# A change to a kernel

A Trainium2 kernel in Tile. Each change is traced through the code before it is run; then its result is given, and at the end why.

## The inputs

From the reference program:

~~~python
D_MODEL = 1024
BATCH = 1
SEQ = 1024
DEPTH = 2
DEC_BATCH = 1
DEC_SEQ = 32
PAST_LEN = 256
CHUNK = 64
N_MIXERS = 2
N_SGU_LAYERS = (DEPTH + 1) // 2
N_POOL_LAYERS = DEPTH // 2
D_SGU = 2 * D_MODEL
SGU_GROUPS = 8
SGU_GROUP_DIM = D_SGU // SGU_GROUPS
SGU_LEN = 128
POOL_WINDOWS = (2, 4, 8, 16)
POOL_GROUPS = len(POOL_WINDOWS)
POOL_GROUP_DIM = D_MODEL // POOL_GROUPS
POOL_MAX_W = max(POOL_WINDOWS)
POOL_STATE = POOL_MAX_W - 1
D_FF = 4 * D_MODEL
N_MOD = 6
EPS = 1e-6
kernel_name = "hybrid_sgu_pool_stream_encoder_step"
_drawn_inputs = setup_inputs
def setup_inputs(seed: int = 0) -> dict:
    key = jax.random.key(seed)
    ks = jax.random.split(key, 20)
    f32 = jnp.float32
    nrm = lambda k, shape, s=1.0: (jax.random.normal(k, shape, f32) * s)
    return {
        "x_prompt": nrm(ks[0], (BATCH, SEQ, D_MODEL)),
        "x_sample": nrm(ks[1], (DEC_BATCH, DEC_SEQ, D_MODEL)),
        "cache_pool": nrm(ks[2], (N_POOL_LAYERS, DEC_BATCH, POOL_STATE, D_MODEL)),
        "c_prompt": nrm(ks[3], (BATCH, D_MODEL)),
        "c_sample": nrm(ks[4], (DEC_BATCH, D_MODEL)),
        "g_norm": 1.0 + nrm(ks[5], (DEPTH, 4, D_MODEL), 0.05),
        "w_ada": nrm(ks[6], (DEPTH, D_MODEL, N_MOD * D_MODEL), 0.5 * D_MODEL ** -0.5),
        "b_ada": nrm(ks[7], (DEPTH, N_MOD * D_MODEL), 0.02),
        "sgu_w_in": nrm(ks[8], (N_SGU_LAYERS, D_MODEL, 2 * D_SGU), D_MODEL ** -0.5),
        "sgu_g_v": 1.0 + nrm(ks[9], (N_SGU_LAYERS, D_SGU), 0.05),
        "sgu_w_s": nrm(ks[10], (N_SGU_LAYERS, SGU_GROUPS, SGU_LEN, SGU_LEN), SGU_LEN ** -0.5),
        "sgu_b_s": 1.0 + nrm(ks[11], (N_SGU_LAYERS, SGU_GROUPS, SGU_LEN), 0.1),
        "sgu_w_out": nrm(ks[12], (N_SGU_LAYERS, D_SGU, D_MODEL), D_SGU ** -0.5),
        "pool_w_grp": nrm(ks[13], (N_POOL_LAYERS, POOL_GROUPS, POOL_GROUP_DIM, POOL_GROUP_DIM), POOL_GROUP_DIM ** -0.5),
        "pool_scale": 1.0 + nrm(ks[14], (N_POOL_LAYERS, D_MODEL), 0.1),
        "ffn_w_up": nrm(ks[15], (DEPTH, D_MODEL, D_FF), D_MODEL ** -0.5),
        "ffn_w_down": nrm(ks[16], (DEPTH, D_FF, D_MODEL), D_FF ** -0.5),
    }
def setup_inputs(seed=0):
    import zlib
    import numpy as np
    out = dict(_drawn_inputs(seed))
    spreads = {}
    factors = {}
    for name, (base, spread) in spreads.items():
        noise = np.random.default_rng([zlib.crc32(name.encode()), seed]).standard_normal(out[name].shape)
        drawn = base * np.exp(spread * noise) if base else spread * noise
        out[name] = __import__('jax').numpy.asarray(drawn.astype(out[name].dtype))
    for name, factor in factors.items():
        out[name] = (out[name] * factor).astype(out[name].dtype)
    return out
~~~

## The kernel

This version passes the check below. Parts that the changes do not touch are left out, as marked.

~~~python
from collections import deque
from contextlib import ExitStack
import concourse.bass as bass
import concourse.tile as tile
from concourse import mybir
from concourse.masks import make_identity
from concourse._compat import with_exitstack
F32 = mybir.dt.float32
F32R = mybir.dt.float32r
AF = mybir.ActivationFunctionType
ALU = mybir.AluOpType
AX = mybir.AxisListType
P = 128
D = 1024
KB = D // P
SEQ = 1024
DEC = 32
SGU = 2048
FF = 4096
EPS = 1e-6
HALO = 16
NV = 2
TILES = [(0, 384, 0), (384, 384, 0), (768, 256, DEC)]
NT = len(TILES)
W_SLOTS = 16
RAW_SLOTS = 3
WINDOWS = (2, 4, 8, 16)
# ... lines 28 to 53 left out
):
    nc = tc.nc
    act = nc.scalar.activation
    mm = nc.tensor.matmul
    time = {"pe": 0.0, "dve": 0.0}
    def tick(us):
        time["pe"] += us
        time["dve"] = max(time["dve"], time["pe"] - 4.0)
    def on_dve(op, fixed, rate):
        def run(out, *args, **kw):
            n = 1
            for k in out.shape[1:]:
                n *= k
            time["dve"] += fixed + n / rate
            return op(out, *args, **kw)
        return run
    tt = on_dve(nc.vector.tensor_tensor, 0.16, 930.0)
    stt = on_dve(nc.vector.scalar_tensor_tensor, 0.16, 840.0)
    ts = on_dve(nc.vector.tensor_scalar, 0.1, 930.0)
    def pool(name, **kw):
        return ctx.enter_context(tc.tile_pool(name=name, bufs=1, reuse_waits="tile", **kw))
    const = pool("const")
    work = pool("work")
# ... lines 77 to 83 left out
    hh = [None] * NT
    hl = [None] * NT
# ... lines 86 to 95 left out
    vecs = [
        (const if i == 1 else small).tile([P, sum(k for _, k in parts)], F32, name=f"vec{i}")
        for i, parts in enumerate(rows)
    ]
    acc = [const.tile([P, KB, HALO + n], F32, name=f"acc{t}") for t, n in enumerate(ncol)]
    xd = [dram.tile([P, KB, n], F32, name=f"xd{t}") for t, n in enumerate(ncol)]
    vd = dram.tile([SEQ + DEC, SGU], F32, name="vd")
    LAST = [(0, 0, P), (P, 0, P), (ncol[-1] - P, P - DEC, DEC)]
    xsd = dram.tile([DEC, KB, P // DEC, ncol[-1]], F32, name="xsd")
    ident = const.tile([P, P], F32, name="ident")
    make_identity(nc, ident)
    onesr = const.tile([P, P], F32R, name="ones")
    one = work.tile([P, 384], F32, tag="c", bufs=3, name="one")
    nc.vector.memset(one[:, :P], 1.0)
    nc.vector.tensor_copy(onesr, one[:, :P])
    ones = onesr.bitcast(F32)
    squares = small.tile([P, DEC], F32, name="squares")
# ... lines 113 to 119 left out
    inv = small.tile([P, 16], F32, name="inv")
    epsT = small.tile([P, 1], F32, name="eps")
    nc.vector.memset(epsT, EPS * D / P)
    for i in range(16):
        nc.vector.memset(inv[:, i : i + 1], 1.0 / (i + 1))
    def A(t, kb, c0=0, w=None):
        w = ncol[t] - c0 if w is None else w
        return acc[t][:, kb, HALO + c0 : HALO + c0 + w]
    def room(part, t, name, dtype=F32):
        return work.tile([P, KB, ncol[t]], dtype, tag=f"h{part}{t}", bufs=1, name=name)
    def ps_up(name):
        return psum.tile([P, 512], F32, tag="pu", bufs=2, name=name)
    def ps_dn(name):
        return psum.tile([P, 512], F32, tag="pd", bufs=3, name=name)
    def ps_ms(name):
        return psum.tile([P, 512], F32, tag="pm", bufs=3, name=name)
    def t_m(name):
        return work.tile([P, 384], F32, tag="m", bufs=3, name=name)
    def t_c(name):
        return work.tile([P, 384], F32, tag="c", bufs=3, name=name)
    def t_st(name):
        return small.tile([P, 4], F32, tag="st", bufs=6, name=name)
    def t_x(name, shape):
        return small.tile(shape, F32, tag="x3", bufs=3, name=name)
    def t_raw(name):
        return work.tile([P, 1024], F32, tag="raw", bufs=RAW_SLOTS, name=name)
    vec_rows = [t_m(f"row{i}") for i in range(3)]
    def load_vectors(i, part):
        at = sum(k for _, k in rows[i][: part.start])
        for ap, k in rows[i][part]:
            nc.scalar.dma_start(vec_rows[i][at : at + k, :P], ap)
            at += k
    csil = small.tile([P, KB, NV], F32, name="csil")
    csil32 = work.tile([P, NV, 256], F32, tag="aa", bufs=2, name="csil32").rearrange(
        "p v (k m) -> p (v k) m", m=32
    )[:, 0:KB, :]
    def turn_conditions():
        raw = vec_rows[2]
        nc.vector.memset(csil32, 0.0)
        act(out=raw[0:16, P : 2 * P], in_=raw[0:16, :P], func=AF.Silu)
        act(out=raw[0:16, 2 * P : 2 * P + 1], in_=epsT[0:16, :], func=AF.Sqrt)
        pt = ps_ms("csilT")
        nc.tensor.transpose(pt[:, 0:16], raw[0:16, P : 2 * P], ident[0:16, 0:16])
        nc.vector.tensor_copy(csil, pt[:, 0:16].rearrange("p (v k) -> p k v", v=NV))
        nc.vector.tensor_copy(csil32[:, :, 0:NV], csil)
    def turn_vectors():
        for raw, v in zip(vec_rows, vecs):
            n = v.shape[1]
            pt = ps_ms("rowT")
            nc.tensor.transpose(pt[:, :n], raw[:n, :P], ident[:n, :n])
            nc.vector.tensor_copy(v, pt[:, :n])
    gT = vecs[0]
    bT = vecs[1]
    pscale = vecs[2][:, 16:24]
    gvT = vecs[2][:, 24:40]
    def g_of(l, f):
        return gT[:, (l * 4 + f) * 8 : (l * 4 + f) * 8 + 8]
    ssx = small.tile([P, 9], F32, name="ssx")
    nc.vector.memset(ssx, 1.0)
    shift = small.tile([P, 2, 2, KB, NV], F32, name="shift")
    coef = small.tile([P, 2, 4, NV, KB], F32, name="coef")
    stream = []
    witem = {}
    def add_w(key, ap, shape):
        stream.append(("w", key, ap, shape))
    def add_ada(l, j):
        sl, q = j // 2, j % 2
        ada_last[(l, sl)] = len(stream)
        stream.append(
            (
                "ada",
                (l, sl, q),
                w_ada[l][q * 512 : (q + 1) * 512, sl * 256 : (sl + 1) * 256].rearrange(
                    "(k p) f -> p k f", p=P
                ),
                (4, 256),
            )
        )
    ada_last = {}
    def add_wide(l, j):
        sl, q = j // 4, j % 4
# ... lines 201 to 211 left out
    def add_x(b):
        if b < 8:
            ap = x_prompt[0, b * P : (b + 1) * P, :]
        else:
            ap = x_sample[0]
        stream.append(("x", b, ap, None))
    def v_item(p, q):
        return (
            ("v", p, q),
            sgu_w_in[0][q * 256 : (q + 1) * 256, SGU + p * 512 : SGU + (p + 1) * 512].rearrange(
                "(k p) f -> p k f", p=P
            ),
            (2, 512),
        )
    def w_vpiece(p):
        for q in range(4):
            add_w(*v_item(p, q))
    def w_groups(n):
        gs, _ = mixes[n]
# ... lines 231 to 248 left out
        l, c, _ = passes[n]
# ... lines 250 to 273 left out
    def some_ada(n):
        for _ in range(min(n, len(rest))):
            add, l, j = rest.pop(0)
            add(l, j)
    for b in range(3):
        add_x(b)
    for q in range(4):
# ... lines 281 to 283 left out
        if q == 0:
            for b in range(3, 6):
                add_x(b)
    first_ada = len(stream)
    for b in range(6, 9):
        add_x(b)
# ... lines 290 to 312 left out
    raws = {}
    loads = {}
    state = {"issued": 0, "next": 0, "raw": 0, "used": 0, "folds": 0}
    deferred = []
    def in_raw(k):
        kind, key = stream[k][:2]
        return kind != "x" and not (kind == "ada" and k < first_ada)
# ... lines 320 to 326 left out
    def issue():
        while state["issued"] < len(stream):
            k = state["issued"]
            kind, key, ap, shape = stream[k]
            if in_raw(k):
                if state["raw"] == RAW_SLOTS:
                    return
                state["raw"] += 1
                r = t_raw(f"raw{k}")
            elif kind == "x":
                r = x_rows[key // 3][:, key % 3] if key < 8 else junk[:, :, P : 2 * P]
            else:
                r = work.tile([P, 1024], F32, tag="W", bufs=W_SLOTS, name=f"raw{k}")
            if kind == "x":
                nr = P if key < 8 else DEC
                i = (nc.scalar if key == 2 else nc.sync).dma_start(
                    r[:nr], ap.rearrange("t (k n) -> t k n", n=P)
                )
            else:
                i = nc.sync.dma_start(r.rearrange("p (a b) -> p a b", a=shape[0]), ap)
            raws[k] = r
            loads[key] = i.ins
            state["issued"] += 1
    def do_w(key, r):
        wh = work.tile([P, 1024], F32R, tag="W", bufs=W_SLOTS, name="wh_" + "_".join(map(str, key)))
        wl = work.tile([P, 1024], F32R, tag="W", bufs=W_SLOTS, name="wl_" + "_".join(map(str, key)))
        act(out=wh, in_=r, func=AF.Copy)
        witem[key] = (wh, wl)
        if key == ("v", 0, 0):
            late_lo.append(lambda: tt(out=wl, in0=r, in1=wh.bitcast(F32), op=ALU.subtract))
        else:
            tt(out=wl, in0=r, in1=wh.bitcast(F32), op=ALU.subtract)
    late_lo = []
    ada_acc = {}
    def ada_finish(l, which, k0, view):
        nk = view.shape[1]
        b = bT[:, l * 48 + which * 8 + k0 : l * 48 + which * 8 + k0 + nk]
        b = b.unsqueeze(2).broadcast_to([P, nk, NV])
        if which in (0, 3):
            tt(out=shift[:, l, which // 3, k0 : k0 + nk, :], in0=view, in1=b, op=ALU.add)
            return
        cf = {1: 0, 2: 1, 4: 2, 5: 3}[which]
        c = coef[:, l, cf, :, k0 : k0 + nk]
        tt(out=c.rearrange("p v k -> p k v"), in0=view, in1=b, op=ALU.add)
        stt(
            out=c,
            in0=c,
            scalar=1.0 if cf in (0, 2) else 0.0,
            in1=g_of(l, cf)[:, k0 : k0 + nk].unsqueeze(1).broadcast_to([P, NV, nk]),
            op0=ALU.add,
            op1=ALU.mult,
        )
    def gather(name, parts):
        pa = ps_ms(name)
        for a, x in enumerate(parts):
            n = x.shape[1] * x.shape[2]
            mm(
                pa[32 * a : 32 * a + 32, :n].rearrange("p (i j) -> p i j", i=x.shape[1]),
                squares,
                x,
                start=True,
                stop=True,
                tile_position=(0, 32 * a),
                skip_group_check=True,
            )
        return pa
    pe_folds = []
    def do_ada_pe(l, sl, q, r):
        if q == 0:
            ada_acc[0] = ps_ms(f"ada{l}_{sl}")
        pa = ada_acc[0]
        for c in range(4):
            mm(
                pa[32 * c : 32 * c + 32, :256],
                csil32[:, 4 * q + c, :],
                r[:, c * 256 : (c + 1) * 256],
                start=q == 0,
                stop=q == 1,
                tile_position=(0, 32 * c),
                skip_group_check=True,
            )
        if q == 0:
            return
        s = t_m(f"adas{l}_{sl}")
        nc.vector.transpose(out=s[:, :256], in_=pa[:, :256])
        def fold():
            x = s[:, :256].rearrange("p (h a j) -> p a h j", h=2, a=4)
            pb = gather(f"adat{l}_{sl}", [x[:, a, :, 0:NV] for a in range(4)])
            ada_finish(
                l, sl // 4, 2 * (sl % 4), pb[:, : 2 * NV].rearrange("p (k v) -> p k v", v=NV)
            )
        pe_folds.append(fold)
    def do_ada(l, sl, q, r, w):
        nq = w // 128
        if q == 0:
            aas = [
                work.tile([P, 512], F32, tag="aa", bufs=2, name=f"aa{l}_{sl}_{w}_{i}")
                for i in range(nq // 2)
            ]
            ada_acc[0] = [aas[v * nq // 4][:, v * w % 512 :][:, :w] for v in range(NV)]
            ada_acc["tiles"] = aas
        aa = ada_acc[0]
        for c in range(8 // nq):
            for v in range(NV):
                x = r[:, c * w : (c + 1) * w]
                k = csil[:, 8 // nq * q + c, v : v + 1]
                if q == 0 and c == 0:
                    ts(aa[v], x, k, None, op0=ALU.mult)
                else:
                    stt(out=aa[v], in0=x, scalar=k, in1=aa[v], op0=ALU.mult, op1=ALU.add)
        if q < nq - 1:
            return
        ns = D // w
        i = sl % ns
        which = sl // ns
        if i == 0:
            ada_acc["sums"] = small.tile([P, NV, DEC], F32, tag="sums", bufs=2, name=f"sums{l}_{which}")
        sums = ada_acc["sums"]
        for j, x in enumerate(ada_acc["tiles"]):
            time["dve"] += 0.1 + 512 / 930.0
            nc.vector.transpose(out=r[:, j * 512 : (j + 1) * 512], in_=x)
        nb = w // DEC
        time["dve"] += 0.1 + 2 * w / 930.0
        nc.vector.tensor_reduce(
            out=sums[:, :, i * nb : (i + 1) * nb],
            in_=r[:, : 2 * w].rearrange("p (v b j) -> p v b j", v=NV, j=DEC),
            op=ALU.add,
            axis=AX.X,
        )
        if i < ns - 1:
            return
        state["folds"] += 1
        def fold():
            state["folds"] -= 1
            x = sums.rearrange("p v (k a) -> p a v k", a=4)
            pa = gather(f"ada{l}_{which}", [x[:, a] for a in range(4)])
            ada_finish(l, which, 0, pa[:, : NV * KB].rearrange("p (v k) -> p k v", v=NV))
        defer(fold, fold_lag[0])
    fold_lag = [3.0]
    def defer(step, us=None):
        at = 0.0 if us is None else max(time["pe"], time["dve"]) + us
        deferred.append((at, step))
    def run_deferred(force=False):
        n = len(deferred)
        while n > 0 and (force or deferred[0][0] <= time["pe"]):
            deferred.pop(0)[1]()
            n -= 1
    def x_squares(b, r):
        nr = P if b < 8 else DEC
        act(
            out=junk[:nr, :, :P],
            in_=r[:nr],
            func=AF.Square,
            accum_out=ssx[:nr, b : b + 1],
        )
    def x_turn(b, r):
        t = min(b // 3, 2)
        c0 = (b - 3 * t) * P
        nr = P if b < 8 else DEC
        for half in range(2):
            pt = ps_ms(f"xT{b}_{half}")
            for i in range(4):
                k = half * 4 + i
                nc.tensor.transpose(
                    pt[:, i * nr : (i + 1) * nr], r[:nr, k, :], ident[:nr, :nr]
                )
            dst = acc[t][:, half * 4 : half * 4 + 4, HALO + c0 : HALO + c0 + nr]
            src = pt[:, : 4 * nr].rearrange("p (a b) -> p a b", a=4)
            if half == 0 or t == 0:
                nc.vector.tensor_copy(dst, src)
            else:
                act(out=dst, in_=src, func=AF.Copy)
    x_turns = deque()
    def do_x(b, r):
        x_squares(b, r)
        if b < 3:
            x_turn(b, r)
        else:
            x_turns.append(lambda: x_turn(b, r))
    def stream_ready():
        k = state["next"]
        if k >= len(stream):
            return False
        if stream[k][0] == "w":
            i = wpos[stream[k][1]] - W_SLOTS // 2
            return i < 0 or worder[i] in wdone
        return True
    def stream_step():
        k = state["next"]
        kind, key, ap, shape = stream[k]
        issue()
        run_deferred(force=folds_hold(kind, key))
        r = raws.pop(k)
        if kind == "w":
            do_w(key, r)
        elif kind == "wide":
            do_ada(*key, r, 512)
        elif kind == "ada":
            if k < first_ada:
                do_ada_pe(*key, r)
            else:
                do_ada(*key, r, 256)
        else:
            do_x(key, r)
        state["next"] += 1
        if in_raw(k):
            state["raw"] -= 1
        issue()
    def folds_hold(kind, key):
        if kind not in ("ada", "wide"):
            return False
        ns = 4 if kind == "ada" else 2
        return key[2] == 0 and key[1] % ns == 0 and state["folds"] > 1
    def stream_waits():
        kind, key = stream[state["next"]][:2]
        if kind == "w":
            return bool(fillers) and wpos[key] > state["used"] + 5 and time["dve"] > time["pe"] + 1.0
        if folds_hold(kind, key):
            return True
        return kind in ("ada", "wide") and time["dve"] > time["pe"] + 0.5
    def need_w(key):
        state["used"] = max(state["used"], wpos[key])
        while key not in witem:
            assert stream_ready(), key
            stream_step()
        return witem[key]
    def need_ada(l, which):
        k = max(ada_last[(l, which * 4 + i)] for i in range(4))
        while state["next"] <= k:
            assert stream_ready()
            stream_step()
        run_deferred(True)
        run_deferred(True)
    def w_finish(key):
        wdone.add(key)
# ... lines 562 to 565 left out
        def open_(f):
            return force or gates.get(f[0], 0.0) <= time["pe"]
# ... lines 568 to 586 left out
    def weave(streams=1):
        if streams:
            n = 0
            run_deferred()
            while n < streams and stream_ready() and not stream_waits():
                stream_step()
                n += 1
        while time["dve"] < time["pe"] and fillers:
            if not pull():
                break
    def finish(tag):
        while any(f[0] == tag for f in fillers):
            pull(True)
    def spread(t, ss, tag, out, dg):
        npr, nsm = TILES[t][1], TILES[t][2]
        blk = [(c * P, P) for c in range(npr // P)] + ([(npr, nsm)] if nsm else [])
        nb = len(blk)
        ms, r0, q = t_st(f"ms_{tag}"), t_st(f"r0_{tag}"), t_st(f"q_{tag}")
        ts(ms[:, :nb], ss[:, :nb], 1.0 / D, EPS, op0=ALU.mult, op1=ALU.add)
        act(out=r0[:, :nb], in_=ms[:, :nb], func=AF.Sqrt)
        nc.vector.reciprocal(out=r0[:, :nb], in_=r0[:, :nb])
        tt(out=q[:, :nb], in0=r0[:, :nb], in1=r0[:, :nb], op=ALU.mult)
        stt(out=q[:, :nb], in0=q[:, :nb], scalar=-0.5, in1=ms[:, :nb], op0=ALU.mult, op1=ALU.mult)
        stt(out=r0[:, :nb], in0=q[:, :nb], scalar=1.5, in1=r0[:, :nb], op0=ALU.add, op1=ALU.mult)
        yield False
        pb = ps_ms(f"pb_{tag}")
        for b, (c0, w) in enumerate(blk):
            act(out=dg[:w, c0 : c0 + w], in_=ident[:w, :w], func=AF.Copy, scale=r0[:w, b : b + 1])
        for b, (c0, w) in enumerate(blk):
# ... lines 616 to 618 left out
    class Stat:
        def __init__(self, t, tag, split=True):
            self.t, self.tag, self.n, self.split = t, tag, ncol[t], split
        def square(self, k, src=None):
# ... lines 623 to 650 left out
            if k + w == KB and self.split:
                self.parts = [
                    work.tile([P, 384], F32R, tag=g, bufs=3, name=f"s{g}_{self.tag}") for g in "cm"
# ... lines 654 to 664 left out
        def finish(self, out):
# ... lines 666 to 672 left out
            r = work.tile([P, 384], F32, tag="rr", bufs=2, name=f"r_{self.tag}")[:, :n]
# ... lines 674 to 679 left out
            yield False
    def residual(st, l, cf, tag, out, store=True, stat=True):
        t = st.t
        n = ncol[t]
        xos = {}
        def load(k2):
            xos[k2] = t_x(f"xo_{tag}_{k2}", [P, 2, n])
            nc.sync.dma_start(xos[k2], xd[t][:, 2 * k2 : 2 * k2 + 2, :])
        got = []
# ... lines 689 to 691 left out
        for half in range(2):
# ... lines 693 to 714 left out
        out.append(st2)
    def modulate(st, l, cf, sh, keep=False):
        t = st.t
        got = []
        yield from st.finish(got)
        yield from apply(t, l, cf, sh, got[0])
    def apply(t, l, cf, sh, r, keep=False):
        hh[t] = room("h", t, f"hh{l}_{cf}_{t}", F32R)
        hl[t] = room("l", t, f"hl{l}_{cf}_{t}", F32R)
# ... lines 724 to 726 left out
        for part in parts:
# ... lines 728 to 752 left out
            yield False
    def first_norm(t):
        n = ncol[t]
        nb = 3
        cp = t_c(f"r_h0_{t}")
        got = []
        yield from spread(t, ssx[:, 3 * t : 3 * t + nb], f"h0_{t}", got, cp)
        act(out=cp[:, :n], in_=got[0][:, :n], func=AF.Copy)
        yield "statistics"
        yield from apply(t, 0, 0, 0, cp, keep=True)
    def products(ps, n, terms):
        last = len(terms) - 1
        tick(3 * len(terms) * (0.004 + n / 2265.0))
        for i, (wh, wl, rh, rl) in enumerate(terms):
            mm(ps[:, :n], wh, rh, start=i == 0, stop=False)
            mm(ps[:, :n], wh, rl, start=False, stop=False)
            mm(ps[:, :n], wl, rh, start=False, stop=i == last)
    ssqv = small.tile([P, 9, 4], F32, name="ssqv")
# ... lines 771 to 793 left out
    def v_end(ps, p, b):
        m = P if b < 8 else DEC
        vt = t_x(f"vt{p}_{b}", [P, 512])
        z = ps
        if b == 8:
            act(out=vt[:m, :], in_=ps[m : 2 * m, :], func=AF.Copy)
            tt(out=vt[:m, :], in0=vt[:m, :], in1=ps[:m, :], op=ALU.add)
            z = vt
        act(out=vt[:m, :], in_=z[:m, :], func=AF.Gelu_apprx_tanh)
        act(out=ps[:m, :], in_=vt[:m, :], func=AF.Square, accum_out=ssqv[:m, b, p : p + 1])
        nc.sync.dma_start(vd[b * P : b * P + m, p * 512 : (p + 1) * 512], vt[:m, :])
    def statistics(h):
        while next(h) != "statistics":
            pass
    def stream_to(kind, key):
        k = max(i for i, s in enumerate(stream) if s[0] == kind and s[1] == key)
        while state["next"] <= k:
            stream_step()
        run_deferred()
    early_ps = [(ps_dn if b < 3 else ps_up)(f"pv0_{b}") for b in range(5)]
    h0, h1, h2 = (first_norm(t) for t in range(NT))
    def early_mm(bs, q):
        wh, wl = witem[("v", 0, q)]
        for second in (False, True):
            for b in bs:
                t, c0 = b // 3, b % 3 * P
                tick(0.46 if second else 0.92)
                for k in range(2):
                    kb = 2 * q + k
                    a_h, a_l = hh[t][:, kb, c0 : c0 + P], hl[t][:, kb, c0 : c0 + P]
                    w = slice(k * 512, k * 512 + 512)
                    for a in (a_h,) if second else (a_h, a_l):
                        mm(
                            early_ps[b],
                            a,
                            (wl if second else wh)[:, w],
                            start=kb == 0 and a is a_h and not second,
                            stop=kb == KB - 1 and second,
                        )
    def early_end(bs):
        for b in bs:
            v_end(early_ps[b], 0, b)
    def conditions(q):
        stream_to("ada", (0, 4 + q, 1))
        stream_to("ada", (0, q, 1))
        pe_folds.pop(0)()
    with tc.manual_schedule():
        load_vectors(2, slice(0, 2))
        issue()
        load_vectors(2, slice(2, 4))
        load_vectors(0, slice(0, 1))
        load_vectors(1, slice(0, 1))
        turn_conditions()
        stream_to("x", 1)
        turn_vectors()
        stream_to("x", 2)
        next(h0)
        conditions(0)
        statistics(h0)
        stream_to("w", ("v", 0, 0))
        pe_folds.pop(0)()
        for q in range(4):
            next(h0)
            if q == 0:
                late_lo.pop()()
            early_mm((0, 1, 2), q)
            if q == 0:
                stream_to("x", 5)
                next(h1)
                x_turns.popleft()()
                x_turns.popleft()()
                next(h1)
                x_turns.popleft()()
                statistics(h1)
            next(h1)
            if q < 3:
                conditions(q + 1)
                stream_to("w", ("v", 0, q + 1))
                early_mm((3,), q)
                pe_folds.pop(0)()
                early_mm((4,), q)
                if q == 2:
                    stream_to("x", 6)
            else:
                early_mm((3, 4), q)
        stream_to("x", 8)
        while x_turns:
            x_turns.popleft()()
        next(h2)
        ps = ps_ms("pv0_5")
        v_mm(ps, 0, 5, range(KB))
        next(h2)
        early_end((0,))
# ... lines 887 to 894 left out
        for _ in h2:
            pass
    hs = []
    for half in range(2):
        x = work.tile([P, 384], F32R, tag="rr", bufs=2, name=f"hs{half}")[:, : 8 * DEC].rearrange(
# ... lines 900 to 905 left out
    rv = small.tile([P, 9], F32, name="rv")
    rms = small.tile([P, 9, 2], F32, name="rms")
    def v_rms(t):
        c = slice(3 * t, 3 * t + 3)
        x, m, q = rv[:, c], rms[:, c, 0], rms[:, c, 1]
        nc.vector.tensor_reduce(out=x, in_=ssqv[:, c, :], op=ALU.add, axis=AX.X)
        ts(m, x, 1.0 / SGU, EPS, op0=ALU.mult, op1=ALU.add)
        act(out=x, in_=m, func=AF.Sqrt)
        nc.vector.reciprocal(out=x, in_=x)
        tt(out=q, in0=x, in1=x, op=ALU.mult)
        stt(out=q, in0=q, scalar=-0.5, in1=m, op0=ALU.mult, op1=ALU.mult)
        stt(out=x, in0=q, scalar=1.5, in1=x, op0=ALU.add, op1=ALU.mult)
# ... lines 918 to 921 left out
        ps = ps_dn(f"pv{p}_{b}")
# ... lines 923 to 951 left out
    def flush():
        while pending:
            pending.pop(0)()
    def t_hid(kind, name):
        return work.tile([P, 384], F32R, tag="h" + kind, bufs=5, name=name)
    def split(dst_hi, dst_lo, src, n):
        act(out=dst_hi[:, :n], in_=src[:, :n], func=AF.Copy)
        tt(out=dst_lo[:, :n], in0=src[:, :n], in1=dst_hi[:, :n].bitcast(F32), op=ALU.subtract)
    def accumulate(t, d, ps, first):
        n = ncol[t]
        if first:
            act(out=A(t, d), in_=ps[:, :n], func=AF.Copy)
        else:
            tt(out=A(t, d), in0=A(t, d), in1=ps[:, :n], op=ALU.add)
    def up_terms(wkey, t):
        wh, wl = need_w(wkey)
        return [
            (wh[:, k * P : (k + 1) * P], wl[:, k * P : (k + 1) * P], hh[t][:, k, :], hl[t][:, k, :])
            for k in range(KB)
        ]
    sgu_stack = ExitStack()
    sgu = sgu_stack.enter_context(tc.tile_pool(name="sgu", bufs=1, reuse_waits="tile"))
    def sgu_group(g):
        wt = sgu.tile([P, P], F32, tag="wt", bufs=2, name=f"wt{g}")
        nc.sync.dma_start(wt, sgu_w_s[0, g])
        bb = sgu.tile([P, P], F32, tag="bs", bufs=2, name=f"bs{g}")
        nc.scalar.dma_start(bb, sgu_b_s[0, g].partition_broadcast(P))
        def turn():
            pt = ps_ms(f"wsT{g}")
            nc.tensor.transpose(pt[:, :P], wt, ident)
            nc.vector.tensor_copy(wt, pt[:, :P])
            nc.vector.memset(wt[64:P, 0:64], 0.0)
        return wt, bb, [turn]
    def sgu_item(p, t, mix, after):
        gs, tiles = mixes[p]
# ... lines 987 to 992 left out
        def inputs(g):
            vl = vls[g] = t_x(f"vl{g}_{t}", [P, 3, 256])
            nc.sync.dma_start(
                vl[:, :nch, :],
                vd[col0 : col0 + npr, g * 256 : (g + 1) * 256].rearrange("(c p) d -> p c d", p=P),
            )
            if nsm:
                nc.gpsimd.memset(vl[:, nch, :], 0.0)
                nc.sync.dma_start(
                    vl[:nsm, nch, :], vd[SEQ : SEQ + nsm, g * 256 : (g + 1) * 256]
                )
        def factors(g):
            wt, _, turn = mix[g]
            while turn:
                turn.pop()()
            wr = wrs[g] = t_m(f"wr{g}_{t}")
            for c in range(nch):
                b = col0 // P + c
                ts(wr[:, c * P : (c + 1) * P], wt, rv[:, b : b + 1], None, op0=ALU.mult)
            if nsm:
                nc.vector.memset(wr[:, npr : npr + nsm], 0.0)
                ts(wr[:nsm, npr : npr + nsm], wt[:nsm, :nsm], rv[:nsm, 8:9], None, op0=ALU.mult)
        us = []
        def up(g, k):
            if k == 0:
                inputs(g)
            ps = ps_up(f"pu{g}_{t}_{k}")
            products(ps, n, up_terms(("u", p, g, k), t))
            if k == 0:
                factors(g)
            if last:
                w_finish(("u", p, g, k))
            u = t_m(f"u{g}_{t}_{k}")
            act(out=u[:, :n], in_=ps[:, :n], func=AF.Gelu_apprx_tanh)
            us.append(u)
# ... lines 1028 to 1107 left out
        def up(j):
            ps = ps_up(f"pf{l}_{c}_{t}_{j}")
            products(ps, n, up_terms(("up", p, j), t))
            if last:
                w_finish(("up", p, j))
            r = t_m(f"r{l}_{c}_{t}_{j}")
            act(out=r[:, :n], in_=ps[:, :n], func=AF.Relu)
            a, b = t_hid("h", f"fh{l}_{c}_{t}_{j}"), t_hid("l", f"fl{l}_{c}_{t}_{j}")
            act(out=r[:, :n], in_=r[:, :n], func=AF.Square)
            split(a, b, r, n)
            hid.append((a, b))
# ... lines 1119 to 1171 left out
        for c0, w, v in segs[t]:
            a = A(t, d, c0, w)
            act(out=a, in_=a, func=AF.Copy, scale=coef[:, 1, 3, v, d : d + 1])
    def turn_last(d):
        half = d // 4
        for i, (c0, _, _) in enumerate(LAST):
            if d % 4 == 0:
                take = ps_up if half == 0 and i < 2 else (ps_ms if half == 0 or i < 2 else ps_dn)
                last_ps[(i, half)] = take(f"yT{i}_{half}")
            nc.tensor.transpose(
                last_ps[(i, half)][:, (d % 4) * P : (d % 4 + 1) * P], A(NT - 1, d, c0, P), ident
            )
    def mix_to_ffn(st, l):
        t = st.t
        out = []
        need_ada(l, 2)
        yield from residual(st, l, 1, f"r1_{l}_{t}", out)
        if l == 1 and t == NT - 1:
            for q in range(P // DEC):
                nc.sync.dma_start(xsd[:, :, q, :], acc[t][DEC * q : DEC * (q + 1), :, HALO:])
        need_ada(l, 4)
        yield from modulate(out[0], l, 2, 3)
    def to_ffn0(st):
        fillers.append((f"ffn0_{st.t}", mix_to_ffn(st, 0)))
# ... lines 1196 to 1202 left out
    def to_pool(st):
# ... lines 1204 to 1206 left out
        def run():
# ... lines 1208 to 1322 left out
            for g in range(4):
# ... lines 1324 to 1327 left out
                else:
                    wg = late.tile([P, 2, 256], F32, tag="wg", bufs=1, name=f"wg{t}_{g}")
# ... lines 1330 to 1342 left out
    def run_ffn(l, after):
        for p, (pl, c, tiles) in enumerate(passes):
            if pl != l:
                continue
            for t in tiles:
                if c == 0:
                    if any(f[0] == f"ffn{l}_{t}" for f in fillers):
                        flush()
                    finish(f"ffn{l}_{t}")
                ffn_item(p, t, after if c == 7 else None)
# ... lines 1353 to 1423 left out
_INS = [
# ... lines 1425 to 1428 left out
_OUTS = [
# ... lines 1430 to 1435 left out
def kernel(**inputs):
# ... lines 1437 to 1445 left out
    for name in _INS:
        a = _np.ascontiguousarray(inputs[name])
        arrays[f"in_{name}_dram"] = a
        args.append(
            nc.dram_tensor(
# ... lines 1451 to 1453 left out
    for i, (shape, dtype) in enumerate(_OUTS):
        dt = _mybir.dt.from_np(_np.dtype(dtype))
        args.append(nc.dram_tensor(f"out_{i}_dram", shape, dt, kind="ExternalOutput").ap())
# ... lines 1457 to 1461 left out
~~~

## The check

Each version is built for the chip and then run in the instruction-level simulator with its race detector on. The run must end, and the outputs must be finite and agree with the reference within bounds. A version can fail by a data race, a semaphore race, a deadlock, NaN or inf, wrong values, a read of memory that it has not written, or a refusal by the build. The simulator fills memory that was never written with NaN and refuses most reads of bytes that still belong to an earlier tile. Tile gives a tile its slot at its first write; tiles of one tag take their slots in the order in which the code first writes them, while other ready work may be reordered; a deadlock over slots is found when the kernel is built.

## Change 1, to the kernel above

~~~diff
--- before.py
+++ after.py
@@ -144,30 +144,15 @@
     def t_raw(name):
         return work.tile([P, 1024], F32, tag="raw", bufs=RAW_SLOTS, name=name)
     vec_rows = [t_m(f"row{i}") for i in range(3)]
-    def load_vectors(i, part):
+    def load_vectors(queue, i, part):
         at = sum(k for _, k in rows[i][: part.start])
         for ap, k in rows[i][part]:
-            nc.scalar.dma_start(vec_rows[i][at : at + k, :P], ap)
+            queue.dma_start(vec_rows[i][at : at + k, :P], ap)
             at += k
     csil = small.tile([P, KB, NV], F32, name="csil")
     csil32 = work.tile([P, NV, 256], F32, tag="aa", bufs=2, name="csil32").rearrange(
         "p v (k m) -> p (v k) m", m=32
     )[:, 0:KB, :]
-    def turn_conditions():
-        raw = vec_rows[2]
-        nc.vector.memset(csil32, 0.0)
-        act(out=raw[0:16, P : 2 * P], in_=raw[0:16, :P], func=AF.Silu)
-        act(out=raw[0:16, 2 * P : 2 * P + 1], in_=epsT[0:16, :], func=AF.Sqrt)
-        pt = ps_ms("csilT")
-        nc.tensor.transpose(pt[:, 0:16], raw[0:16, P : 2 * P], ident[0:16, 0:16])
-        nc.vector.tensor_copy(csil, pt[:, 0:16].rearrange("p (v k) -> p k v", v=NV))
-        nc.vector.tensor_copy(csil32[:, :, 0:NV], csil)
-    def turn_vectors():
-        for raw, v in zip(vec_rows, vecs):
-            n = v.shape[1]
-            pt = ps_ms("rowT")
-            nc.tensor.transpose(pt[:, :n], raw[:n, :P], ident[:n, :n])
-            nc.vector.tensor_copy(v, pt[:, :n])
     gT = vecs[0]
     bT = vecs[1]
     pscale = vecs[2][:, 16:24]
@@ -281,7 +266,7 @@
         for j in (8 + 2 * q, 9 + 2 * q, 2 * q, 2 * q + 1):
             add_ada(0, j)
         add_w(*v_item(0, q))
-        if q == 0:
+        if q == 1:
             for b in range(3, 6):
                 add_x(b)
     first_ada = len(stream)
@@ -339,7 +324,7 @@
                 r = work.tile([P, 1024], F32, tag="W", bufs=W_SLOTS, name=f"raw{k}")
             if kind == "x":
                 nr = P if key < 8 else DEC
-                i = (nc.scalar if key == 2 else nc.sync).dma_start(
+                i = nc.sync.dma_start(
                     r[:nr], ap.rearrange("t (k n) -> t k n", n=P)
                 )
             else:
@@ -352,11 +337,7 @@
         wl = work.tile([P, 1024], F32R, tag="W", bufs=W_SLOTS, name="wl_" + "_".join(map(str, key)))
         act(out=wh, in_=r, func=AF.Copy)
         witem[key] = (wh, wl)
-        if key == ("v", 0, 0):
-            late_lo.append(lambda: tt(out=wl, in0=r, in1=wh.bitcast(F32), op=ALU.subtract))
-        else:
-            tt(out=wl, in0=r, in1=wh.bitcast(F32), op=ALU.subtract)
-    late_lo = []
+        tt(out=wl, in0=r, in1=wh.bitcast(F32), op=ALU.subtract)
     ada_acc = {}
     def ada_finish(l, which, k0, view):
         nk = view.shape[1]
@@ -390,32 +371,6 @@
                 skip_group_check=True,
             )
         return pa
-    pe_folds = []
-    def do_ada_pe(l, sl, q, r):
-        if q == 0:
-            ada_acc[0] = ps_ms(f"ada{l}_{sl}")
-        pa = ada_acc[0]
-        for c in range(4):
-            mm(
-                pa[32 * c : 32 * c + 32, :256],
-                csil32[:, 4 * q + c, :],
-                r[:, c * 256 : (c + 1) * 256],
-                start=q == 0,
-                stop=q == 1,
-                tile_position=(0, 32 * c),
-                skip_group_check=True,
-            )
-        if q == 0:
-            return
-        s = t_m(f"adas{l}_{sl}")
-        nc.vector.transpose(out=s[:, :256], in_=pa[:, :256])
-        def fold():
-            x = s[:, :256].rearrange("p (h a j) -> p a h j", h=2, a=4)
-            pb = gather(f"adat{l}_{sl}", [x[:, a, :, 0:NV] for a in range(4)])
-            ada_finish(
-                l, sl // 4, 2 * (sl % 4), pb[:, : 2 * NV].rearrange("p (k v) -> p k v", v=NV)
-            )
-        pe_folds.append(fold)
     def do_ada(l, sl, q, r, w):
         nq = w // 128
         if q == 0:
@@ -490,19 +445,21 @@
                 nc.tensor.transpose(
                     pt[:, i * nr : (i + 1) * nr], r[:nr, k, :], ident[:nr, :nr]
                 )
-            dst = acc[t][:, half * 4 : half * 4 + 4, HALO + c0 : HALO + c0 + nr]
-            src = pt[:, : 4 * nr].rearrange("p (a b) -> p a b", a=4)
-            if half == 0 or t == 0:
-                nc.vector.tensor_copy(dst, src)
-            else:
-                act(out=dst, in_=src, func=AF.Copy)
+            x_copy(b, half, pt, half == 1)
+    def x_copy(b, half, pt, on_act):
+        t = min(b // 3, 2)
+        c0 = (b - 3 * t) * P
+        nr = P if b < 8 else DEC
+        dst = acc[t][:, half * 4 : half * 4 + 4, HALO + c0 : HALO + c0 + nr]
+        src = pt[:, : 4 * nr].rearrange("p (a b) -> p a b", a=4)
+        if on_act:
+            act(out=dst, in_=src, func=AF.Copy)
+        else:
+            nc.vector.tensor_copy(dst, src)
     x_turns = deque()
     def do_x(b, r):
         x_squares(b, r)
-        if b < 3:
-            x_turn(b, r)
-        else:
-            x_turns.append(lambda: x_turn(b, r))
+        x_turns.append(lambda: x_turn(b, r))
     def stream_ready():
         k = state["next"]
         if k >= len(stream):
@@ -522,10 +479,7 @@
         elif kind == "wide":
             do_ada(*key, r, 512)
         elif kind == "ada":
-            if k < first_ada:
-                do_ada_pe(*key, r)
-            else:
-                do_ada(*key, r, 256)
+            do_ada(*key, r, 256)
         else:
             do_x(key, r)
         state["next"] += 1
@@ -603,8 +557,7 @@
         nb = len(blk)
         ms, r0, q = t_st(f"ms_{tag}"), t_st(f"r0_{tag}"), t_st(f"q_{tag}")
         ts(ms[:, :nb], ss[:, :nb], 1.0 / D, EPS, op0=ALU.mult, op1=ALU.add)
-        act(out=r0[:, :nb], in_=ms[:, :nb], func=AF.Sqrt)
-        nc.vector.reciprocal(out=r0[:, :nb], in_=r0[:, :nb])
+        act(out=r0[:, :nb], in_=ms[:, :nb], func=AF.Abs_reciprocal_sqrt)
         tt(out=q[:, :nb], in0=r0[:, :nb], in1=r0[:, :nb], op=ALU.mult)
         stt(out=q[:, :nb], in0=q[:, :nb], scalar=-0.5, in1=ms[:, :nb], op0=ALU.mult, op1=ALU.mult)
         stt(out=r0[:, :nb], in0=q[:, :nb], scalar=1.5, in1=r0[:, :nb], op0=ALU.add, op1=ALU.mult)
@@ -810,72 +763,225 @@
         while state["next"] <= k:
             stream_step()
         run_deferred()
-    early_ps = [(ps_dn if b < 3 else ps_up)(f"pv0_{b}") for b in range(5)]
-    h0, h1, h2 = (first_norm(t) for t in range(NT))
-    def early_mm(bs, q):
-        wh, wl = witem[("v", 0, q)]
-        for second in (False, True):
-            for b in bs:
-                t, c0 = b // 3, b % 3 * P
-                tick(0.46 if second else 0.92)
-                for k in range(2):
-                    kb = 2 * q + k
-                    a_h, a_l = hh[t][:, kb, c0 : c0 + P], hl[t][:, kb, c0 : c0 + P]
-                    w = slice(k * 512, k * 512 + 512)
-                    for a in (a_h,) if second else (a_h, a_l):
-                        mm(
-                            early_ps[b],
-                            a,
-                            (wl if second else wh)[:, w],
-                            start=kb == 0 and a is a_h and not second,
-                            stop=kb == KB - 1 and second,
-                        )
+    early_ps = {}
+    h2 = first_norm(NT - 1)
     def early_end(bs):
         for b in bs:
             v_end(early_ps[b], 0, b)
-    def conditions(q):
-        stream_to("ada", (0, 4 + q, 1))
-        stream_to("ada", (0, q, 1))
-        pe_folds.pop(0)()
+    where = {(s[0], s[1]): k for k, s in enumerate(stream)}
+    fresh = onesr.unsqueeze(1).broadcast_to([P, 4, P])
+    held = {}
+    def got(kind, key):
+        k = where[(kind, key)]
+        if k not in held:
+            held[k] = raws.pop(k)
+        return held[k]
+    def slot(name, make):
+        if name not in held:
+            held[name] = make()
+        return held[name]
+    def warm(n):
+        w = slot("warm", lambda: ps_up("warm"))
+        for _ in range(n):
+            mm(w.rearrange("p (a b) -> p a b", a=4), onesr, fresh, start=True, stop=True)
+    def silu():
+        act(out=vec_rows[2][0:16, P : 2 * P], in_=vec_rows[2][0:16, :P], func=AF.Silu)
+    def csilT():
+        nc.tensor.transpose(
+            slot("csilT", lambda: ps_ms("csilT"))[:, 0:16],
+            vec_rows[2][0:16, P : 2 * P],
+            ident[0:16, 0:16],
+        )
+    def csil_copy():
+        nc.vector.tensor_copy(csil, held["csilT"][:, 0:16].rearrange("p (v k) -> p k v", v=NV))
+        nc.vector.tensor_copy(csil32[:, :, 0:NV], csil)
+    def rowT(i):
+        n = vecs[i].shape[1]
+        nc.tensor.transpose(
+            slot(f"rowT{i}", lambda: ps_dn(f"rowT{i}"))[:, :n], vec_rows[i][:n, :P], ident[:n, :n]
+        )
+    def vec(i):
+        n = vecs[i].shape[1]
+        nc.vector.tensor_copy(vecs[i], held[f"rowT{i}"][:, :n])
+    def xsq(b):
+        x_squares(b, got("x", b))
+    def xT(b, half):
+        pt = slot(f"xT{b}_{half}", lambda: ps_ms(f"xT{b}_{half}"))
+        for i in range(4):
+            nc.tensor.transpose(
+                pt[:, i * P : (i + 1) * P], got("x", b)[:, half * 4 + i, :], ident
+            )
+    def xc(b, half):
+        x_copy(b, half, held[f"xT{b}_{half}"], b >= 3 and half == 1)
+    def ada(sl, q):
+        pa = slot(f"ada{sl}", lambda: (ps_up if sl % 4 < 2 else ps_ms)(f"ada0_{sl}"))
+        r = got("ada", (0, sl, q))
+        for c in range(4):
+            mm(
+                pa[32 * c : 32 * c + 32, :256],
+                csil32[:, 4 * q + c, :],
+                r[:, c * 256 : (c + 1) * 256],
+                start=q == 0,
+                stop=q == 1,
+                tile_position=(0, 32 * c),
+                skip_group_check=True,
+            )
+    def adas(sl):
+        s = slot(f"adas{sl}", lambda: t_x(f"adas0_{sl}", [P, 256]))
+        nc.vector.transpose(out=s, in_=held[f"ada{sl}"][:, :256])
+    def adat(sl):
+        x = held[f"adas{sl}"].rearrange("p (h a j) -> p a h j", h=2, a=4)
+        held[f"adat{sl}"] = gather(f"adat0_{sl}", [x[:, a, :, 0:NV] for a in range(4)])
+    def cf(sl):
+        ada_finish(
+            0,
+            sl // 4,
+            2 * (sl % 4),
+            held[f"adat{sl}"][:, : 2 * NV].rearrange("p (k v) -> p k v", v=NV),
+        )
+    def ms(t):
+        m = slot(f"ms{t}", lambda: t_st(f"ms_h0_{t}"))[:, :3]
+        ts(m, ssx[:, 3 * t : 3 * t + 3], 1.0 / D, EPS, op0=ALU.mult, op1=ALU.add)
+    def nr(t):
+        m = held[f"ms{t}"][:, :3]
+        r0 = slot(f"nr{t}", lambda: t_st(f"r0_h0_{t}"))[:, :3]
+        q = t_st(f"q_h0_{t}")[:, :3]
+        act(out=r0, in_=m, func=AF.Abs_reciprocal_sqrt)
+        tt(out=q, in0=r0, in1=r0, op=ALU.mult)
+        stt(out=q, in0=q, scalar=-0.5, in1=m, op0=ALU.mult, op1=ALU.mult)
+        stt(out=r0, in0=q, scalar=1.5, in1=r0, op0=ALU.add, op1=ALU.mult)
+    def dg(t):
+        cp = slot(f"dg{t}", lambda: t_c(f"r_h0_{t}"))
+        for b in range(3):
+            act(
+                out=cp[:, b * P : (b + 1) * P],
+                in_=ident,
+                func=AF.Copy,
+                scale=held[f"nr{t}"][:, b : b + 1],
+            )
+    def pb(t):
+        p = slot(f"pb{t}", lambda: ps_ms(f"pb_h0_{t}"))
+        for b in range(3):
+            c = slice(b * P, (b + 1) * P)
+            mm(p[:, c], ones, held[f"dg{t}"][:, c], start=True, stop=True)
+    def spread_copy(t):
+        act(out=held[f"dg{t}"], in_=held[f"pb{t}"][:, :384], func=AF.Copy)
+    def mt(t, k):
+        a = slot(
+            f"mt{t}_{k}", lambda: work.tile([P, 384], F32, tag="hh", bufs=5, name=f"mt{t}_{k}")
+        )
+        stt(
+            out=a,
+            in0=A(t, k),
+            scalar=coef[:, 0, 0, 0, k : k + 1],
+            in1=held[f"dg{t}"],
+            op0=ALU.mult,
+            op1=ALU.mult,
+        )
+    def hi(t, k):
+        hh[t] = slot(f"hh{t}", lambda: room("h", t, f"hh0_0_{t}", F32R))
+        act(
+            out=hh[t][:, k, :],
+            in_=held[f"mt{t}_{k}"],
+            func=AF.Identity,
+            bias=shift[:, 0, 0, k, 0:1],
+            scale=1.0,
+        )
+    def lo(t, k):
+        hl[t] = slot(f"hl{t}", lambda: room("l", t, f"hl0_0_{t}", F32R))
+        stt(
+            out=hl[t][:, k, :],
+            in0=held[f"mt{t}_{k}"],
+            scalar=shift[:, 0, 0, k, 0:1],
+            in1=hh[t][:, k, :].bitcast(F32),
+            op0=ALU.add,
+            op1=ALU.subtract,
+        )
+    def whi(q):
+        key = ("v", 0, q)
+        witem[key] = tuple(
+            work.tile([P, 1024], F32R, tag="W", bufs=W_SLOTS, name=f"w{a}_v_0_{q}") for a in "hl"
+        )
+        act(out=witem[key][0], in_=got("w", key), func=AF.Copy)
+    def wlo(q):
+        key = ("v", 0, q)
+        wh, wl = witem[key]
+        tt(out=wl, in0=got("w", key), in1=wh.bitcast(F32), op=ALU.subtract)
+        state["raw"] -= 1
+        issue()
+    left = {b: 8 * 3 for b in range(5)}
+    def pv(b, a, w):
+        ps = slot(f"pv0_{b}", lambda: (ps_dn if b < 3 else ps_up)(f"pv0_{b}"))
+        early_ps[b] = ps
+        mm(ps, a, w, start=left[b] == 24, stop=left[b] == 1)
+        left[b] -= 1
+    def high(b, k):
+        t, c0 = b // 3, b % 3 * P
+        tick(0.46)
+        w = witem[("v", 0, k // 2)][0][:, k % 2 * 512 : k % 2 * 512 + 512]
+        for h in (hh, hl):
+            pv(b, h[t][:, k, c0 : c0 + P], w)
+    def low(b, q):
+        t, c0 = b // 3, b % 3 * P
+        tick(0.46)
+        for k in range(2):
+            w = witem[("v", 0, q)][1][:, k * 512 : k * 512 + 512]
+            pv(b, hh[t][:, 2 * q + k, c0 : c0 + P], w)
+    steps = {
+        "silu": silu,
+        "csilT": csilT,
+        "csil": csil_copy,
+        "rowT": rowT,
+        "vec": vec,
+        "xsq": xsq,
+        "xT": xT,
+        "xc": xc,
+        "ada": ada,
+        "adas": adas,
+        "adat": adat,
+        "cf": cf,
+        "ms": ms,
+        "nr": nr,
+        "dg": dg,
+        "pb": pb,
+        "r": spread_copy,
+        "mt": mt,
+        "hh": hi,
+        "hl": lo,
+        "wh": whi,
+        "wl": wlo,
+        "h": high,
+        "l": low,
+        "warm": warm,
+    }
+    order = """
+        silu xT0_0 xsq0 csilT xT0_1 xc0_0 csil xsq1 xT1_0 xc0_1 rowT0 xT1_1 vec0 xc1_0 xsq2 xT2_0
+        rowT1 xc1_1 xT2_1 vec1 ada4_0 ms0 nr0 rowT2 xc2_0 dg0 warm1 ada4_1 vec2 xc2_1 warm1 pb0
+        adas4 ada0_0 r0 adat4 ada0_1 cf4 mt0_0 adas0 wh0 mt0_1 warm2 adat0 cf0 hh0_0 wl0 warm2
+        ada5_0 hh0_1 hl0_0 warm2 ada5_1 hl0_1 h1_0 adas5 h0_0 ada1_0 adat5 h2_0 cf5 h2_1 mt0_2
+        ada1_1 mt0_3 l1_0 adas1 l2_0 wh1 adat1 h1_1 cf1 h0_1 hh0_2 wl1 xT3_0 xsq3 xT3_1 xc3_0 xT4_0
+        xsq4 hl0_2 l0_0 xT4_1 xc4_0 h1_2 xsq5 h0_2 h2_2 xc4_1 l1_1 ms1 nr1 l2_1 xc3_1 l0_1 hh0_3
+        xT5_0 dg1 hl0_3 xT5_1 ada6_0 xc5_0 xc5_1 ada6_1 pb1 adas6 ada2_0 r1 ada2_1 wh2 mt1_0 adat6
+        h1_3 adas2 h2_3 hh1_0 mt1_2 adat2 ada7_0 cf6 hh1_2 hl1_0 h0_3 cf2 hl1_2 h3_0 h4_0 mt0_4
+        ada7_1 mt0_5 hh0_4 ada3_0 adas7 hh0_5 h3_2 mt1_1 adat7 h4_2 mt1_4 hh1_1 ada3_1 cf7 hh1_4
+        mt1_3 l4_0 l3_0 adas3 wh3 l4_1 hl1_1 adat3 hl0_4 hh1_3 l3_1 h4_1 mt0_7 h1_4 cf3 hl1_4 hh0_7
+        h3_1 hl0_5 h2_4 mt1_5 h3_4 h0_4 mt0_6 hh1_5 h2_5 mt1_6 hh0_6 h1_5 hl1_3 h4_4 hh1_6 hl1_5
+        h0_5 h4_3 hl0_6 h4_5 hl0_7 h3_3 wl2 h1_7 h2_6 h3_5 mt1_7 l1_2 wl3 hh1_7 l2_2 l0_2 hl1_6 l3_2
+        hl1_7 l4_2 h1_6 h4_6 h4_7 h2_7 h0_7 l1_3 h0_6 l2_3 h3_7 h3_6 l4_3 l3_3 l0_3
+    """
     with tc.manual_schedule():
-        load_vectors(2, slice(0, 2))
+        load_vectors(nc.scalar, 2, slice(0, 2))
         issue()
-        load_vectors(2, slice(2, 4))
-        load_vectors(0, slice(0, 1))
-        load_vectors(1, slice(0, 1))
-        turn_conditions()
-        stream_to("x", 1)
-        turn_vectors()
-        stream_to("x", 2)
-        next(h0)
-        conditions(0)
-        statistics(h0)
-        stream_to("w", ("v", 0, 0))
-        pe_folds.pop(0)()
-        for q in range(4):
-            next(h0)
-            if q == 0:
-                late_lo.pop()()
-            early_mm((0, 1, 2), q)
-            if q == 0:
-                stream_to("x", 5)
-                next(h1)
-                x_turns.popleft()()
-                x_turns.popleft()()
-                next(h1)
-                x_turns.popleft()()
-                statistics(h1)
-            next(h1)
-            if q < 3:
-                conditions(q + 1)
-                stream_to("w", ("v", 0, q + 1))
-                early_mm((3,), q)
-                pe_folds.pop(0)()
-                early_mm((4,), q)
-                if q == 2:
-                    stream_to("x", 6)
-            else:
-                early_mm((3, 4), q)
+        load_vectors(nc.gpsimd, 0, slice(0, 1))
+        load_vectors(nc.gpsimd, 1, slice(0, 1))
+        load_vectors(nc.gpsimd, 2, slice(2, 4))
+        act(out=vec_rows[2][64:80, P : P + 1], in_=epsT[64:80, :], func=AF.Silu)
+        nc.vector.memset(csil32, 0.0)
+        warm(12)
+        for step in order.split():
+            name = step if step in steps else step.rstrip("0123456789_")
+            steps[name](*(int(i) for i in step[len(name) :].split("_") if i))
+        state["next"] = where[("x", 6)]
         stream_to("x", 8)
         while x_turns:
             x_turns.popleft()()
@@ -973,9 +1079,10 @@
     sgu = sgu_stack.enter_context(tc.tile_pool(name="sgu", bufs=1, reuse_waits="tile"))
     def sgu_group(g):
         wt = sgu.tile([P, P], F32, tag="wt", bufs=2, name=f"wt{g}")
-        nc.sync.dma_start(wt, sgu_w_s[0, g])
         bb = sgu.tile([P, P], F32, tag="bs", bufs=2, name=f"bs{g}")
-        nc.scalar.dma_start(bb, sgu_b_s[0, g].partition_broadcast(P))
+        with tc.issue_after(loads[("v", 2, 3)]):
+            nc.sync.dma_start(wt, sgu_w_s[0, g])
+            nc.sync.dma_start(bb, sgu_b_s[0, g].partition_broadcast(P))
         def turn():
             pt = ps_ms(f"wsT{g}")
             nc.tensor.transpose(pt[:, :P], wt, ident)
~~~

### Trace

1. Hunks in order.
- `load_vectors` takes a queue. `turn_conditions` and `turn_vectors` go, so `ps_ms` loses "csilT" and three "rowT".
- x rows 3..5 move in the stream to after `v_item(0, 1)`.
- The x DMA for key 2 moves to `nc.sync`.
- `late_lo` and `do_ada_pe` go.
- `x_copy` is split out. `do_x` always queues the turn. `stream_step` always calls `do_ada`.
- `spread` uses `AF.Abs_reciprocal_sqrt` in place of Sqrt plus reciprocal.
- The early phase becomes a fixed step list touching, among others, tags pu (2), pd (3), pm (3), x3 (3), st (6), c (3), hh (5), W (16), raw (3).
- `sgu_group` DMAs go on sync behind `loads[("v", 2, 3)]`.

2. Loads. `got` pops `raws[k]`, so each item must already be issued. The stream order is x0-2, ada 4,4,0,0, v0, ada 5,5,1,1, v1, x3-5, ada 6,6,2,2, v2, ada 7,7,3,3, v3, x6-8. Only "w" items are `in_raw` before `first_ada`. The first `issue()` gives raw slots to v0, v1, v2 and stops at v3, so all 16 ada items and x0-5 are out. `wl0` lowers `state["raw"]` and issues v3 ahead of `wh3`. No key is missing.

3. Tag W. The 16 ada loads fill all 16 slots. `wh0` and `wl0` need two releases. ada4_0, ada4_1, ada0_0 and ada0_1 come before `wh0` in the list, which frees four slots. `wh1` follows ada5 and ada1, and `wh2`, `wh3` follow further ada steps. The slots suffice. The sync queue waits on no W slot here.

4. Tag pd, 3 slots. Writes in order: rowT0, rowT1, rowT2, pv0_1 (`h1_0`), pv0_0, pv0_2. vec0, vec1 and vec2 precede `h1_0`, so every rowT is released.

5. Tag pu, 2 slots. Writes in order: warm (`warm(12)`), ada4, ada0, ada5, ada1, pv0_3, pv0_4. Slices 4, 0, 5 and 1 have `sl % 4 < 2`, so they use pu. The warm tile is held until its last matmul. The list reads "ada4_0 … warm1 ada4_1 … adas4 ada0_0 … adas0 … warm2 ada5_0 hh0_1 hl0_0 warm2 ada5_1". ada0_0 takes ada4's slot after adas4, and ada5_0 takes ada0's after adas0. The last warm2 precedes ada5_1, so ada1_0 finds a slot. pv0_3 and pv0_4 come after adas1. The warm output `[P, 4, 128]` is 512 fp32, one bank, with `start=True` on each matmul.

6. Tag pm, 3 slots, walked by live set.
- xT0_0, csilT, xT0_1 are live. xc0_0 and csil free two before xT1_0. xc0_1 precedes xT1_1, and xc1_0, xc1_1 precede xT2_0, xT2_1.
- xc2_0 and xc2_1 precede pb0. adat4 joins, r0 and cf4 free both. adat0, adat5 and adat1 each close by cf.
- xT3_0, xT3_1, xc3_0, xT4_0, xT4_1 give three live (3_1, 4_0, 4_1). xc4_0, xc4_1, xc3_1 empty the tag.
- xT5_0, xT5_1, ada6 give three. xc5_0 and xc5_1 leave ada6. pb1 joins, adas6 frees ada6, ada2 joins, r1 frees pb1.
- adat6 joins ada2, adas2 frees ada2. adat2 and ada7 give three (adat6, adat2, ada7). cf6 and cf2 leave ada7.
- ada3 joins, adas7 frees ada7, adat7 joins, cf7, adas3, adat3, cf3 follow.
The peak is 3 and each new write follows its release in the list.

7. Tag hh, 5 slots. A tile mt lives until its `hl`. Through hl0_3 at most two are live. Then: mt1_0, mt1_2, both freed by hl1_0, hl1_2. mt0_4, mt0_5, mt1_1, mt1_4, mt1_3 make five. hl1_1 and hl0_4 give three. mt0_7 gives four, hl1_4 and hl0_5 give two (1_3, 0_7). mt1_5, mt0_6, mt1_6 give five. hl1_3, hl1_5, hl0_6, hl0_7 precede mt1_7. The count fits. `t_hid("h")` uses the same tag, shape, 4-byte size and `bufs=5`.

8. Are coef and shift written before they are read? cf(4+q) has which = 1 and writes `coef[:, 0, 0, :, 2q:2q+2]`. cf(q) writes shift for the same k.
- cf4 precedes mt0_0, mt0_1; cf5 precedes mt0_2, mt0_3; cf6 precedes mt0_4, mt0_5, mt1_4; cf7 precedes mt0_7, mt0_6.
- cf0 precedes hh0_0; cf1 precedes hh0_2; cf2 precedes hh0_4, hh1_4.
- k = 6, 7 need cf3: the list reads "mt0_7 h1_4 cf3 hl1_4 hh0_7", so cf3 is ahead.
`ada_finish` reads `g_of(0, 0)` from vec0 and `bT` from vec1, both before cf4. `csil` precedes ada4_0, with `csil32` zeroed first.

9. Do matmul operands exist? `high(b, k)` reads hh and hl at k and wh of k//2.
- Tile 0: hl0_0 before h1_0; hl0_1 before h2_1; hl0_2 before h1_2; hl0_3 before h1_3; hl0_4 before h1_4; hl0_5 before h2_5; hl0_7 before h1_7; hl0_6 before h2_6.
- Tile 1: hl1_0 before h3_0; hl1_2 before h3_2; hl1_1 before h4_1; hl1_4 before h3_4; hl1_5 before h4_5; hl1_3 before h4_3; hl1_6, hl1_7 before h4_6, h4_7.
- `low(b, q)` reads hh at 2q, 2q+1 and wl. l1_0 follows hh0_1, wl0. l1_1 reads hh0 at k = 2 and 3.

10. Following l1_1. The list reads "h0_2 h2_2 xc4_1 l1_1 ms1 nr1 l2_1 xc3_1 l0_1 hh0_3". `low(1, 1)` runs `hh[t][:, 2 * q + k, c0 : c0 + P]` for k = 0, 1, that is kb 2 and 3. `hi(0, 3)` is the only writer of `hh[0][:, 3, :]`, and hh0_3 appears once, after l1_1, l2_1 and l0_1. mt0_3 came earlier but writes only its own tile. Tile records dependencies in code order, so the matmul of l1_1 reads `hh[0][:, 3, 128:256]` first, and the later activation waits for that read. This holds on every schedule.

11. What do those bytes hold? `room("h", 0, …)` uses tag "hh0" with `bufs=1`. The lines that define `x_rows` and `junk` are left out. `x_rows[0]` is indexed to `[P, 3, 8, 128]`, 3072 fp32, the size of a `[P, 8, 384]` room, so an earlier tenant of the slot is likely. With one, the simulator refuses the read as another tile's bytes. Without one, the bytes are never-written memory, which holds the NaN fill. Both are a read of bytes this tile has not written.

12. Remaining places. Tile 1 lows: l4_0 follows hh1_1; l4_1 follows hh1_3; l1_2 follows wl2; l1_3 follows wl3, hh0_6, hh0_7; l4_3 follows hh1_7. Each b has 8 highs and 4 lows, 16 + 8 = 24 matmuls, matching `left`. The dummy Silu writes `vec_rows[2][64:80, P]` from `epsT`, starting at partition 64. The Trainium skill does not say whether `Abs_reciprocal_sqrt` is accepted; a Newton step follows it. The gpsimd loads are fp32 to fp32. `loads[("v", 2, 3)]` depends on left-out lines.

13. Weighing. The slot walks show no cycle. A build refusal of the new activation or the broadcast moving operand is possible but nothing printed shows it. The read of `hh[0][:, 3, :]` by l1_1 before hh0_3 is certain. The forecast is a failure on that unwritten read.

Verdict before the run: it reads memory that it has not written, or goes out of bounds (chance of passing: 4 in 100).

### Result

The version read memory that it had not written, or went out of bounds.

~~~text
RuntimeError: Attempt to read data for sbuf tensor hh0_0_0_310 (id: 60) accessed memory that's potentially conflicting with
  - x_rows0_121 (line 129, id: 26)
~~~

## Trying a fix

Steps 10 and 11 found it: hh0_0_0 is `hh[0]`, and x_rows0 still owns the bytes that l1_1 reads. Step 12 misplaced l4_1: it too precedes its writer, hh1_3. Both writes must come first; mt and cf1 already precede the new places.

~~~diff
--- before.py
+++ after.py
@@ -961,9 +961,9 @@
         ada5_0 hh0_1 hl0_0 warm2 ada5_1 hl0_1 h1_0 adas5 h0_0 ada1_0 adat5 h2_0 cf5 h2_1 mt0_2
         ada1_1 mt0_3 l1_0 adas1 l2_0 wh1 adat1 h1_1 cf1 h0_1 hh0_2 wl1 xT3_0 xsq3 xT3_1 xc3_0 xT4_0
-        xsq4 hl0_2 l0_0 xT4_1 xc4_0 h1_2 xsq5 h0_2 h2_2 xc4_1 l1_1 ms1 nr1 l2_1 xc3_1 l0_1 hh0_3
+        xsq4 hl0_2 l0_0 xT4_1 xc4_0 h1_2 xsq5 h0_2 h2_2 xc4_1 hh0_3 l1_1 ms1 nr1 l2_1 xc3_1 l0_1
         xT5_0 dg1 hl0_3 xT5_1 ada6_0 xc5_0 xc5_1 ada6_1 pb1 adas6 ada2_0 r1 ada2_1 wh2 mt1_0 adat6
         h1_3 adas2 h2_3 hh1_0 mt1_2 adat2 ada7_0 cf6 hh1_2 hl1_0 h0_3 cf2 hl1_2 h3_0 h4_0 mt0_4
         ada7_1 mt0_5 hh0_4 ada3_0 adas7 hh0_5 h3_2 mt1_1 adat7 h4_2 mt1_4 hh1_1 ada3_1 cf7 hh1_4
-        mt1_3 l4_0 l3_0 adas3 wh3 l4_1 hl1_1 adat3 hl0_4 hh1_3 l3_1 h4_1 mt0_7 h1_4 cf3 hl1_4 hh0_7
+        mt1_3 l4_0 l3_0 adas3 wh3 hh1_3 l4_1 hl1_1 adat3 hl0_4 l3_1 h4_1 mt0_7 h1_4 cf3 hl1_4 hh0_7
         h3_1 hl0_5 h2_4 mt1_5 h3_4 h0_4 mt0_6 hh1_5 h2_5 mt1_6 hh0_6 h1_5 hl1_3 h4_4 hh1_6 hl1_5
         h0_5 h4_3 hl0_6 h4_5 hl0_7 h3_3 wl2 h1_7 h2_6 h3_5 mt1_7 l1_2 wl3 hh1_7 l2_2 l0_2 hl1_6 l3_2
~~~

Every `low` now follows the two hh slices and the wl that it reads, and every `high` follows its hh, hl and wh. Neither move alters the order of first writes in a tag, nor the five live mt tiles, nor the 24 matmuls per row block. The build already went through. What remains is a later fault that the stopped run hid, in left-out lines or in the accuracy of `Abs_reciprocal_sqrt`; a pass is likely. Chance of passing: 84 in 100.

The patched version passed the check.

The pass confirms both moves together; neither was tested alone, and the patched version was not run on a chip. Moving `hh0_3` and `hh1_3` ahead of their readers cures the fault and keeps the whole change. On ScalarE `hh0_3` now precedes `nr1` and `xc3_1`. The message names the tile and no instruction. Of the two moves only that of `hh0_3` concerns `hh[0]`, and `l1_1` is the first step in the list that reads a slice of `hh[0]` before its writer.

## Why change 1 failed

The rule is the check's refusal to read bytes that still belong to an earlier tile: a slot taken at the first slice's write does not make the other slices written. The order comes from the code. Before the change, `next(h0)` ran before each `early_mm((0, 1, 2), q)` and likely wrote both blocks; that part of `apply` is left out. A chip would multiply stale x bytes by `wl`, which spoils the low-order correction.

The trace in hindsight. Step 10 decided it. Step 11 rested on the left-out `x_rows` lines, and the message confirms an earlier tenant.

Step 12 is false in "l4_1 follows hh1_3". The order reads "l4_1 hl1_1 adat3 hl0_4 hh1_3". The trace missed this second fault of the same kind; no run showed it by itself, and the patched version mends it. Step 12 also lists `l1_2` and `l1_3` under "Tile 1 lows", but row block 1 belongs to tile 0, since `t` is `b // 3`; what it says of their writers holds.

Step 6 is false in "adat4 joins, r0 and cf4 free both": `r0` precedes `adat4`, so `pb0` is already free. The peak of 3 stands.

Step 1 is false where it says that `ps_ms` loses "csilT": the new `csilT` step still calls `ps_ms("csilT")`, as step 6 counts it, and only the three "rowT" tiles move, to `ps_dn`.

The first run reached a read in the simulator, so the build had accepted `Abs_reciprocal_sqrt` and the broadcast operand and found no slot deadlock. The patched version's pass also puts the outputs within bounds.

To carry over. When steps are put into a new order by hand, expand each step to every slice it reads, here both `2 * q` and `2 * q + 1`, and find that slice's writer earlier in the list. A tile that already has its slot can still hold the previous tenant's bytes in slices not yet written.
